# A change to a kernel

A Trainium2 kernel in raw Bass. Each change is traced through the code before it is run; then its result is given, and at the end why.

## The inputs

From the reference program:

~~~python
D_MODEL = 1024
BATCH = 1
SEQ = 2048
DEPTH = 1
D_MIX = D_MODEL
GLA_WIDTH = D_MIX // 2
GLA_HEADS = 4
GLA_DV = GLA_WIDTH // GLA_HEADS
GLA_DK = GLA_DV // 2
GLA_KW = GLA_HEADS * GLA_DK
GLA_GATE_RANK = 16
GLA_GATE_NORM = 16.0
SSD_WIDTH = D_MIX - GLA_WIDTH
SSD_HEADDIM = 64
SSD_HEADS = SSD_WIDTH // SSD_HEADDIM
SSD_GROUPS = 2
SSD_HPG = SSD_HEADS // SSD_GROUPS
SSD_STATE = 128
SSD_CONV = 4
SSD_CONV_CH = SSD_WIDTH + 2 * SSD_GROUPS * SSD_STATE
CHUNK = 64
IN_SPLITS = [GLA_KW, GLA_KW, GLA_WIDTH, GLA_WIDTH, GLA_GATE_RANK,
             SSD_WIDTH, SSD_CONV_CH, SSD_HEADS]
D_IN = sum(IN_SPLITS)
N_EXPERTS = 32
TOP_K = 4
D_FF = D_MODEL
SWIGLU_LIMIT = 7.0
SWIGLU_ALPHA = 1.702
EPS = 1e-6
GROUP_EPS = 1e-5
kernel_name = "hymba_gla_ssd_moe_block"
_drawn_inputs = setup_inputs
def setup_inputs(seed: int = 0) -> dict:
    key = jax.random.key(seed)
    ks = jax.random.split(key, 24)
    f32 = jnp.float32
    def nrm(k, shape, fan_in):
        return jax.random.normal(k, shape, f32) * (fan_in ** -0.5)
    def gain(k, shape):
        return 1.0 + 0.02 * jax.random.normal(k, shape, f32)
    dt = jnp.exp(jax.random.uniform(ks[9], (DEPTH, SSD_HEADS), f32, math.log(1e-3), math.log(1e-1)))
    return {
        "x": jax.random.normal(ks[0], (BATCH, SEQ, D_MODEL), f32),
        "norm_mix_w": gain(ks[1], (DEPTH, D_MODEL)),
        "w_in": nrm(ks[2], (DEPTH, D_MODEL, D_IN), D_MODEL),
        "gla_w_alpha_up": nrm(ks[3], (DEPTH, GLA_GATE_RANK, GLA_KW), GLA_GATE_RANK),
        "gla_b_alpha": 0.1 * jax.random.normal(ks[4], (DEPTH, GLA_KW), f32) + 2.0,
        "gla_norm_w": gain(ks[5], (DEPTH, GLA_WIDTH)),
        "ssd_conv_w": nrm(ks[6], (DEPTH, SSD_CONV, SSD_CONV_CH), SSD_CONV),
        "ssd_conv_b": 0.02 * jax.random.normal(ks[7], (DEPTH, SSD_CONV_CH), f32),
        "ssd_dt_bias": dt + jnp.log(-jnp.expm1(-dt)),
        "ssd_A_log": jnp.log(jax.random.uniform(ks[10], (DEPTH, SSD_HEADS), f32, 1.0, 16.0)),
        "ssd_D": gain(ks[11], (DEPTH, SSD_HEADS)),
        "ssd_norm_w": gain(ks[12], (DEPTH, SSD_WIDTH)),
        "w_out": nrm(ks[13], (DEPTH, D_MIX, D_MODEL), D_MIX),
        "norm_ffn_w": gain(ks[14], (DEPTH, D_MODEL)),
        "router_w": nrm(ks[15], (DEPTH, D_MODEL, N_EXPERTS), D_MODEL),
        "router_b": 0.01 * jax.random.normal(ks[16], (DEPTH, N_EXPERTS), f32),
        "moe_w_gate": nrm(ks[17], (DEPTH, N_EXPERTS, D_MODEL, D_FF), D_MODEL),
        "moe_b_gate": 0.02 * jax.random.normal(ks[18], (DEPTH, N_EXPERTS, D_FF), f32),
        "moe_w_up": nrm(ks[19], (DEPTH, N_EXPERTS, D_MODEL, D_FF), D_MODEL),
        "moe_b_up": 0.02 * jax.random.normal(ks[20], (DEPTH, N_EXPERTS, D_FF), f32),
        "moe_w_down": nrm(ks[21], (DEPTH, N_EXPERTS, D_FF, D_MODEL), D_FF),
        "moe_b_down": 0.02 * jax.random.normal(ks[22], (DEPTH, N_EXPERTS, D_MODEL), f32),
        "final_norm_w": gain(ks[23], (D_MODEL,)),
    }
def setup_inputs(seed=0):
    import zlib
    import numpy as np
    out = dict(_drawn_inputs(seed))
    spreads = {}
    factors = {'gla_norm_w': 2.925,
     'moe_b_gate': 7.698,
     'moe_b_up': 8.0,
     'moe_b_down': 7.262,
     'final_norm_w': 2.91}
    for name, (base, spread) in spreads.items():
        noise = np.random.default_rng([zlib.crc32(name.encode()), seed]).standard_normal(out[name].shape)
        drawn = base * np.exp(spread * noise) if base else spread * noise
        out[name] = __import__('jax').numpy.asarray(drawn.astype(out[name].dtype))
    for name, factor in factors.items():
        out[name] = (out[name] * factor).astype(out[name].dtype)
    return out
~~~

## The kernel

This version passes the check below. Parts that the changes do not touch are left out, as marked.

~~~python
from contextlib import ExitStack
import math
import numpy as np
import concourse.bass as bass
from concourse import mybir
ALU = mybir.AluOpType
ACT = mybir.ActivationFunctionType
F32 = mybir.dt.float32
I32 = mybir.dt.int32
U32 = mybir.dt.uint32
BF16 = mybir.dt.bfloat16
F32R = mybir.dt.float32r
# ... lines 13 to 16 left out
TILES = SEQ // P
# ... lines 18 to 29 left out
PAIRS = TILES // 2
# ... lines 31 to 115 left out
def build(nc, x, columns, shared, moe_cols, w_in, gla_w_alpha_up, w_out, router_w, moe_w_gate, moe_w_up, moe_w_down, final_norm_w, out):
    with ExitStack() as ctx:
# ... lines 118 to 272 left out
        def after(eng, step, n):
# ... lines 274 to 276 left out
            eng.wait_ge(S[s], n * len(STEPS[s]) + (i + 1))
# ... lines 278 to 280 left out
        a_uh, v_ul, pe_un = sem("a_uh"), sem("v_ul"), sem("pe_un")
        d_un, d_st = ([sem(f"{n}{s}") for s in range(4)] for n in ("d_un", "d_st"))
# ... lines 283 to 302 left out
        d_fin, d_out = ([sem(f"{n}{b}") for b in range(k)] for n, k in (("d_fin", BUFS), ("d_out", PAIRS - BUFS + 1)))
# ... lines 304 to 306 left out
        N_CONST = 4
        POOL_SETUP, DVE_SETUP, ACT_SETUP = 14, 14, 1
        def parameters_ready(eng):
            eng.wait_ge(d_const, 16 * N_CONST)
            eng.wait_ge(setup_p, POOL_SETUP)
            eng.wait_ge(setup_v, DVE_SETUP)
        def rounds(eng, body):
            for at in range(3):
                body(at, at)
            with eng.Fori(3, PAIRS - 2) as s:
                body(s, 3)
            for at in range(PAIRS - 2, PAIRS):
                body(at, at)
        def parts(at):
            return at >= 1, at >= 2, at < PAIRS - 1, at + 2 < PAIRS
        def kind(n):
            return [("x", 0, O_XBC), ("x", 0, O_XBC + 256), ("x", 0, O_XBC + 512), ("x", 0, O_XBC + 768),
                    ("in", 0, O_QK), ("in", 4, O_QK), ("in", 0, O_V), ("in", 4, O_V), ("in", 0, O_G), ("in", 4, O_G),
                    ("in", 0, O_Z), ("in", 4, O_Z), ("out", 0, 0), ("out", 4, 0), ("out", 0, HALF), ("out", 4, HALF)][n]
        def released(eng, s, n, at):
            if n < 4:
                after(eng, ("pe_x.x0", "pe_x.x1", "pe_x.x2", "pe_x.x3")[n], s)
            elif n % 2:
                after(eng, {5: "pe_in.qb", 7: "pe_in.vb", 9: "pe_in.gb", 11: "pe_in.zb", 13: "pe_op.b0", 15: "pe_op.b1"}[n],
                      s - 1 if n > 11 else s)
# ... lines 332 to 338 stand in the diff
            return n > 2 * P
        def rows_of(n):
            return [(r, o, min(w, n - o)) for r, (o, w) in enumerate(ROWS) if r < 2 or wide(n)]
        def width(r, n):
            return min(ROWS[r][1], n - ROWS[r][0])
        def unit_out(q):
            if q >= 8:
                return yT[:, 2 * (q - 8):2 * (q - 8) + 2, :], bd[:, 2 * (q - 8):2 * (q - 8) + 2]
            return (ubuf, bgu[:, KD + q - 1:KD + q + 1]) if q % 2 else (gbuf, bgu[:, q:q + 2])
        def last_chunks(eng):
            return [eng.value_load(tot[0:1, c:c + 1], min_val=c + 1, max_val=CHUNKS) for c in range(KINDS)]
        def chunk_loops(eng, last, chunk, after_wide):
            for c, n in enumerate(SIZES):
                with eng.Fori(last[c - 1] if c else 0, last[c]) as i:
                    chunk(i, n)
                if wide(n) and not wide(SIZES[c + 1]):
                    n_wide = last[c]
                    after_wide(n_wide)
            return n_wide, last[-1]
        def expert_of(eng, i):
            return eng.value_load(sched[0:1, bass.ds(i, 1)], min_val=0, max_val=E - 1)
        @block.sync
        def _(sp):
            sp.dma_start(xin[:, :], x[0, 0:P, :]).then_inc(d_x, 16)
            sp.dma_start(xres[:, 1, :], x[0, P:2 * P, :]).then_inc(d_x1, 16)
            small = [
                (cols[:, :], columns),
                (shr[:, :], shared[0].partition_broadcast(P)),
                (w_up[0:RANK, :], gla_w_alpha_up[0]),
                (rw[:, :, :], router_w[0].rearrange("(k p) e -> p k e", p=P)),
            ]
            assert len(small) == N_CONST
            for dst, src in small:
                sp.dma_start(dst, src).then_inc(d_const, 16)
            wv = w_in[0].rearrange("(k p) n -> p k n", p=P)
            ov = w_out[0].rearrange("(k p) n -> p k n", p=P)
            sp.dma_start(wsm[:, :, 0:RANK], wv[:, :, O_A:O_A + RANK]).then_inc(d_wsm, 16)
            sp.dma_start(wsm[:, :, RANK:], wv[:, :, O_DT:O_DT + SH]).then_inc(d_wsm, 16)
# ... lines 377 to 402 stand in the diff
                released(sp, PAIRS - 1, n, PAIRS - 1)
                sp.dma_start(u2[:, n % 4, :, :].bitcast(F32), split_d[n]).then_inc(d_un[n % 4], 16)
            def residual(p, t):
                after(sp, "pe_th.th2", (p - 1) * 2 + t)
                sp.wait_ge(d_h2[t], p * 16)
                sp.dma_start(xres[:, t, :], x[0, bass.ds((p * 2 + t) * P, P), :]).then_inc(d_xres[t], 16)
            def sum_out(p, t):
                sp.dma_start(xacc_d[bass.ds((p * 2 + t) * P, P), :], xres[:, t, :]).then_inc(d_x2[t], 16)
            def h2_out(p, t):
                after(sp, "act_h2.h2", p * 2 + t)
                sp.dma_start(h2_d[bass.ds((p * 2 + t) * P, P), :], xres[:, t, :]).then_inc(d_h2[t], 16)
            def load(e, q):
                w = moe_w_down if q >= 8 else (moe_w_gate, moe_w_up)[q % 2]
                c = (q - 8 if q >= 8 else q // 2) * UC
                v_ = w[0].rearrange("e (k p) f -> p (e k) f", p=P)
                sp.dma_start(raw[:, q % RING, :, :], v_[:, bass.ds(e * KD, KD), c:c + UC]).then_inc(d_raw[q % RING], 16)
            for n in range(4):
# ... lines 420 to 450 stand in the diff
            last_unit(15)
            end = PAIRS - 1
            after(sp, "dve_x2.a1", end - 1)
            sum_out(end - 1, 0)
            after(sp, "dve_x2.b1", end - 1)
            sum_out(end - 1, 1)
            h2_out(end - 1, 0)
            h2_out(end - 1, 1)
            residual(end, 0)
            residual(end, 1)
            after(sp, "dve_xz.a1", 0)
            sum_out(end, 0)
            h2_out(end, 0)
            after(sp, "dve_xz.b1", 0)
            sum_out(end, 1)
            h2_out(end, 1)
            after(sp, "pe_rk.rank", TILES - 1)
            after(sp, "act_rt.exp", TILES - 1)
            sp.dma_start(mcols[:, :, :].rearrange("p e c -> p (e c)"), moe_cols).then_inc(d_mcols, 16)
            sp.wait_ge(tiles_known, 1)
            for t in range(2):
                sp.wait_ge(d_slots[t], 8 * TOPK * TILES)
            row = sp.value_load(sched[1:2, 0:1], min_val=0, max_val=SLOTS - 3 * P)
            sp.dma_start(tab[:, :, :], tab_d[bass.ds(row, 3 * P), :].rearrange("(b p) two -> p b two", p=P)).then_inc(d_tab0, 16)
# ... lines 475 to 507 left out
            def rows_done(p):
                for t in (2 * p, 2 * p + 1):
                    sp.wait_ge(f_dve, t + (1 if p < 4 else 3))
                    sp.dma_start(out[0, t * P:(t + 1) * P, :], rows_of_tile(t)).then_inc(d_out[min(p, PAIRS - BUFS)], 16)
# ... lines 512 to 527 left out
            for p in range(3, PAIRS):
                rows_done(p)
            for b in range(PAIRS - BUFS):
                sp.wait_ge(d_out[b], 32)
            sp.wait_ge(d_out[PAIRS - BUFS], 32 * BUFS)
            sp.wait_ge(d_last, 32)
        @block.gpsimd
        def _(pool):
# ... lines 536 to 608 left out
            def body(s, at):
                rec, post, tx, more = parts(at)
                q = s - 2
                n = (3, 7, 13)[at] if at < 3 else s * 10 - (9 if at == PAIRS - 1 else 8)
                if post:
# ... lines 614 to 617 left out
                n = n + (3 if at >= 3 else 2 if post else 0)
# ... lines 619 to 625 left out
                if post:
# ... lines 627 to 752 left out
            for p in range(PAIRS):
# ... lines 754 to 756 left out
            roots(TILES, 2, TILES + 1, 2 * PAIRS + 1)
            for b in range(PAIRS - BUFS):
                pool.wait_ge(d_out[b], 32)
            pool.wait_ge(d_out[PAIRS - BUFS], 32 * BUFS)
# ... lines 761 to 767 left out
        def _(act):
# ... lines 769 to 776 left out
                    if t == 0:
                        act.wait_ge(d_spare, 32)
                    else:
                        after(act, "pe_tx.tx", 1)
                else:
                    after(act, "pe_th.th2", (p - 1) * 2 + t)
                    act.wait_ge(d_h2[t], p * 16)
                act.dma_start(xres[:, t, :], x[0, bass.ds((p * 2 + t) * P, P), :]).then_inc(d_xres[t], 16)
            def sum_out(p, t):
                act.dma_start(xacc_d[bass.ds((p * 2 + t) * P, P), :], xres[:, t, :]).then_inc(d_x2[t], 16)
            def h2_out(p, t):
                after(act, "act_h2.h2", p * 2 + t)
                act.dma_start(h2_d[bass.ds((p * 2 + t) * P, P), :], xres[:, t, :]).then_inc(d_h2[t], 16)
            def norm_sq(j):
                second = isinstance(j, int) and j == 1
                if second:
                    act.wait_ge(d_x1, 16)
                elif isinstance(j, int) and j == 0:
                    act.wait_ge(d_x, 16)
                else:
                    act.wait_ge(d_x, j * 16)
                src = xres[:, 1, :] if second else xin[:, :]
                done(act.activation(junk[:, :], src, ACT.Square, scale=1.0 / 32.0, accum_out=st[:, 0:1]), "act_norm.sq")
            def norm_xn(j):
# ... lines 801 to 811 stand in the diff
                if not (isinstance(s, int) and s == 0):
                    after(act, "pe_in.zb", s - 1)
                copy(hhi[:, :, :], hraw[:, :, :], "act_h.hi")
            def pair_cols(ap, n):
                return ap.rearrange("p (k i) -> p k i", k=n)
            def x_out(s, n):
                after(act, f"pe_x.x{n}", s)
                copy(xT[:, 2 * n:2 * n + 2, TAPS - 1:], pair_cols(pp[n % 2][:, :], 2), f"act_x.x{n}")
            def rows_out(s, name, t, dst):
                after(act, f"pe_in.{name}", s)
                copy(dst, pp[t][:, :], f"act_in.{name}")
            def decays(r):
                after(act, "pe_rec.seg", r)
                after(act, "dve_s.ds", r - 1)
                done(act.activation(e16[:, :], p_e16, ACT.Exp), "act_rec.e16")
                after(act, "dve_xw.xw", r - 1)
                done(act.activation(elt[:, :, :].rearrange("p h i -> p (h i)"), seg[:, :], ACT.Exp), "act_rec.elt")
                after(act, "pe_rec.cum", r)
                after(act, "dve_g.dg", r - 1)
                done(act.activation(eb[:, :, :], p_eb.rearrange("p (a b) -> p a b", a=2), ACT.Exp,
                                    scale=1.0 / GATE_NORM), "act_rec.eb")
                after(act, "pe_gst.gst", r - 1)
                after(act, "dve_y.y2", r - 1)
                done(act.activation(e1[:, :], pg[:, 0:KW], ACT.Exp, scale=1.0 / GATE_NORM), "act_rec.e1")
# ... lines 836 to 857 left out
            def ssd_squares(r):
                after(act, "dve_y.y", r)
                after(act, "p_rs.rstd", r - 1)
                for g in range(SG):
                    c = act.activation(junk[:, g * 256:(g + 1) * 256], yb[:, g * 256:(g + 1) * 256], ACT.Square,
                                       scale=1.0 / 16.0, accum_out=sts[:, g:g + 1])
                done(c, "act_sqs.sqs")
            def sum_sq(j, t):
                done(act.activation(junk[:, :], xres[:, t, :], ACT.Square, scale=1.0 / 32.0,
                                    accum_out=sto[:, t:t + 1]), "act_sq.sq")
            def h2_of(p, t):
                after(act, "p_out.rstd", p * 2 + t)
                act.wait_ge(d_x2[t], p * 16 + 16)
                done(act.activation(xres[:, t, :], xres[:, t, :], ACT.Copy, scale=sto[:, 2 + t:3 + t]), "act_h2.h2")
            def mixed_hi(u, t, before):
                after(act, "dve_mt.mT", u)
                after(act, "pe_op.b1", before)
                copy(mhi[:, t, :], mT[:, :, :].rearrange("p k i -> p (k i)"), "act_mh.mh")
            def gates(j):
                after(act, "dve_rt.neg", j)
                after(act, "dve_gate.gate", j - 1)
                done(act.activation(ex[:, :], top[:, 0:TOPK], ACT.Exp, bias=neg[:, 0:1],
                                    accum_out=exs[:, 0:1]), "act_rt.exp")
            def body(s, at):
# ... lines 882 to 888 stand in the diff
                    sum_out(q, 0)
                    sum_sq(q * 2, 0)
                    after(act, "act_sq.sq", q * 2)
                    after(act, "dve_x2.b1", q)
                    sum_out(q, 1)
                    sum_sq(q * 2 + 1, 1)
                after(act, "dve_cv.carry", p)
                x_out(s, 0)
                if post:
                    for t in range(2):
                        h2_of(q, t)
                        h2_out(q, t)
                x_out(s, 1)
# ... lines 902 to 913 stand in the diff
                    if post:
                        after(act, "act_sq.sq", q * 2 + 1)
                    elif rec:
                        after(act, "act_sqs.sqs", a - 2)
                    norm_sq(a + 3)
                x_out(s, 3)
                if tx:
                    norm_xn(a + 3)
                if rec:
                    residual(p, 0, not post)
                after(act, "dve_sp.dtb", s)
                done(act.activation(dtl[:, :, :], dt0[:, :, :], ACT.Abs), "act_sp.ad")
                after(act, "act_sp.ad", s)
                done(act.activation(dtl[:, :, :], dtl[:, :, :], ACT.Exp, scale=-1.0), "act_sp.ed")
                after(act, "dve_sp.zb", s)
                done(act.activation(zl[:, :, :], zb[:, :, :], ACT.Abs), "act_sp.az")
# ... lines 930 to 937 stand in the diff
                    gates(q * 2)
                if rec:
                    tok_out(b)
                    if tx:
                        after(act, "act_norm.sq", a + 3)
# ... lines 943 to 954 stand in the diff
                done(act.activation(zl[:, :, :], zl[:, :, :], ACT.Ln, bias=1.0), "act_sp.lz")
                if rec:
# ... lines 957 to 963 stand in the diff
                    x_in(a + 4)
                after(act, "pe_rec.out", b)
                rows_out(s, "vb", 1, v[:, 1, :])
# ... lines 967 to 973 stand in the diff
                        after(act, "act_sqs.sqs", b)
                    else:
                        after(act, "act_norm.sq", a + 3)
                    norm_sq(a + 4)
                if post:
                    gates(q * 2 + 1)
# ... lines 980 to 1000 stand in the diff
                    copy(smT[0:SMALL, :], pm[0:SMALL, 0:PW], "act_sm.sm")
                after(act, "dve_y.y", a - 2)
                rows_out(s, "za", 0, gz[:, 0, 1, :])
# ... lines 1004 to 1011 stand in the diff
                    after(act, "act_sqs.sqs", b)
# ... lines 1013 to 1020 stand in the diff
                after(act, "act_sqg.sqg", a)
                ssd_squares(a)
            norm_sq(0)
            norm_xn(0)
# ... lines 1025 to 1035 stand in the diff
            act.activation(aneg, aneg, ACT.Exp).then_inc(setup_a, 1)
            after(act, "act_norm.sq", 1)
            norm_sq(2)
            norm_xn(2)
            rounds(act, body)
            end, z = PAIRS - 1, TILES - 1
            after(act, "act_sqs.sqs", z - 1)
            after(act, "dve_x2.a1", end - 1)
            sum_sq(z - 3, 0)
            after(act, "act_sq.sq", z - 3)
            after(act, "dve_x2.b1", end - 1)
            sum_sq(z - 2, 1)
            mixed_hi(z - 1, 0, end - 1)
            decays(z)
            tok_out(z)
            h2_of(end - 1, 0)
            qk_out(z)
            h2_of(end - 1, 1)
            after(act, "act_sq.sq", z - 2)
            gla_squares(z)
            after(act, "act_sqg.sqg", z)
            ssd_squares(z)
            mixed_hi(z, 1, end - 1)
            after(act, "act_sqs.sqs", z)
            after(act, "dve_xz.a1", 0)
            sum_sq(z - 1, 0)
            gates(z - 3)
            h2_of(end, 0)
            gates(z - 2)
# ... lines 1065 to 1068 left out
            gates(z - 1)
            gates(z)
# ... lines 1071 to 1152 left out
        def _(dve):
            def set_(inst):
                inst.then_inc(setup_v, 1)
            set_(dve.memset(gst[:, :, :], 0.0))
            set_(dve.memset(sst[:, :], 0.0))
            set_(dve.memset(xT[:, :, :], 0.0))
            set_(dve.memset(exs[:, :], 0.0))
            set_(dve.memset(qT[:, :, :], 0.0))
            dve.wait_ge(setup_p, POOL_SETUP)
            dve.wait_ge(d_const, 16 * N_CONST)
            set_(dve.tensor_copy(iota_e[:, :], iot[:, 0:E]))
            set_(dve.tensor_copy(tokf[:, :], iot[:, E + 1:E + 2]))
            set_(dve.tensor_copy(pcol[:, :], iot[:, E + 1:E + 2]))
            set_(dve.tensor_scalar(m_mid[:, :], m_le[:, :], mid2[:, 0:1], None, ALU.subtract))
            dve.wait_ge(setup_v, 9)
            set_(dve.tensor_scalar(cbase[:, :], iota_e[:, :], float(STRIDE), -1.0, ALU.mult, ALU.add))
            set_(dve.tensor_scalar(slotf[:, 0:1], tokf[:, :], float(SEQ), None, ALU.add))
            dve.wait_ge(setup_v, 11)
            set_(dve.tensor_copy(spare[:, 0:1], slotf[:, 0:1]))
            set_(dve.memset(spare[:, 1:2], 0))
            set_(dve.memset(pm[:, :], 0.0))
            def tt(out_, a, b, op, step):
                done(dve.tensor_tensor(out_, a, b, op), step)
            def heads(ap8, n, w):
                return ap8.unsqueeze(2).to_broadcast([P, n, w])
            def over(ap, n):
# ... lines 1179 to 1186 stand in the diff
                after(dve, "pe_tx.tx", j)
                for b in range(2):
                    c = dve.tensor_tensor(hraw[:, 4 * b:4 * b + 4, half * P:(half + 1) * P], v3(tp[:, b * HALF:(b + 1) * HALF], 4),
                                          heads(nw[:, 4 * b:4 * b + 4], 4, P), ALU.mult)
                done(c, "dve_hT.hT")
            def h_lo(s):
                after(dve, "act_h.hi", s)
                tt(hlo[:, :, :], hraw[:, :, :], hhi[:, :, :].bitcast(F32), ALU.subtract, "dve_h.lo")
            def taps(s, tap):
                for k in range(KD):
                    src = xT[:, k, TAPS - 1 - tap:TAPS - 1 - tap + PW]
                    w = cw[:, TAPS - 1 - tap, k:k + 1]
                    if tap == 0:
                        c = dve.tensor_scalar(cv[:, k, :], src, w, cb_[:, k:k + 1], ALU.mult, ALU.add)
                    else:
                        c = dve.scalar_tensor_tensor(out=cv[:, k, :], in0=src, scalar=w, in1=cv[:, k, :],
                                                     op0=ALU.mult, op1=ALU.add)
                done(c, f"dve_cv.c{tap}")
                after(dve, f"dve_cv.c{tap}", s)
            def mix_gla(r, b, s):
                after(dve, "p_rg.rstd", r)
                after(dve, "act_gz.gz", s)
                after(dve, "pe_tm.tm", r - 1)
                for h in range(GH):
                    hs = slice(h * DV, (h + 1) * DV)
# ... lines 1212 to 1335 left out
                tt(hot[:, :, :], over(iota_e[:, :], TOPK), heads(idxf[:, 0:TOPK], TOPK, E), ALU.is_equal, R + "hot")
                after(dve, R + "hot", j)
                done(dve.tensor_reduce(mask[:, :], hot[:, :, :].rearrange("p k e -> p e k"),
                                       mybir.AxisListType.X, ALU.add), R + "mask")
            def gate(q, t):
                j = q * 2 + t
                after(dve, "act_rt.exp", j)
                done(dve.reciprocal(exs[:, 1:2], exs[:, 0:1]), "dve_gate.rs")
                after(dve, "dve_gate.rs", j)
                done(dve.tensor_scalar(pair[:, t, :, 1], ex[:, :], exs[:, 1:2], None, ALU.mult), "dve_gate.gate")
            def place(q, t):
                j = q * 2 + t
                R = "dve_pos."
                after(dve, "pe_rk.rank", j)
                tt(pos[:, :], p_pre, cbase[:, :], ALU.add, R + "pos")
                after(dve, R + "pos", j)
                tt(hp[:, :, :], hot[:, :, :], over(pos[:, :], TOPK), ALU.mult, R + "hp")
                after(dve, R + "hp", j)
                done(dve.tensor_reduce(slotf[:, :], hp[:, :, :], mybir.AxisListType.X, ALU.add), R + "slotf")
                after(dve, R + "slotf", j)
                done(dve.tensor_copy(sloti[:, t, :], slotf[:, :]), R + "sloti")
                tt(cbase[:, :], p_cnt, cbase[:, :], ALU.add, R + "cnt")
                after(dve, "dve_rt.tok", j)
                done(dve.tensor_scalar(tokf[:, :], tokf[:, :], float(P), None, ALU.add), R + "tokn")
            def body(s, at):
# ... lines 1361 to 1367 stand in the diff
                if tx:
                    after(dve, "pe_sm.sm", s)
                    after(dve, "dve_h.lo", s)
                    h_rows(a + 2, 0)
                if rec:
# ... lines 1373 to 1391 stand in the diff
                    if post:
                        after(dve, "pe_lg.lg", q * 2)
                    mixed_T(a - 2)
                if post:
# ... lines 1396 to 1409 stand in the diff
                if post:
                    h2_T(q * 2 + 1, a - 2)
                    place(q, 0)
                ramps(a, 0, s)
                if rec:
                    mix_ssd(b)
                after(dve, "act_x.x3", s)
                if rec:
                    after(dve, "pe_ssd.inter", b)
                taps(s, 0)
                if tx:
                    h_rows(a + 3, 1)
                if rec:
# ... lines 1423 to 1434 stand in the diff
                    if post:
                        after(dve, "pe_lg.lg", q * 2 + 1)
                    after(dve, "dve_ml.ml", a - 2)
                    mixed_T(b)
                if post:
# ... lines 1440 to 1462 stand in the diff
                        after(dve, ("pe_op.a0", "pe_op.b0")[t], p)
                        add_out(t, 0, ("dve_x2.a0", "dve_x2.b0")[t], t)
                ssd_y(a, 0, s)
                ssd_decay(a)
                if post:
                    place(q, 1)
                if rec:
                    for t in range(2):
# ... lines 1471 to 1481 stand in the diff
            rounds(dve, body)
            def last_h2T(j, t):
                after(dve, "pe_th.th2", j)
                if j < z - 1:
                    after(dve, "pe_sm.sm", end)
                    after(dve, "act_h.hi", end)
                    after(dve, "dve_h.lo", end)
                else:
                    after(dve, "pe_lg.lg", j - 2)
                done(turned(fw, hraw[:, :, t * P:(t + 1) * P]), "dve_th.h2T")
            steps = [0]
            def step(inst):
                inst.then_inc(sched_step, 1)
                steps[0] += 1
                dve.wait_ge(sched_step, steps[0])
            end, z = PAIRS - 1, TILES - 1
            mix_ssd(z - 1)
            ssd_add(z - 1)
            ramps(z, 1, end)
            after(dve, "dve_ml.ml", z - 2)
            mixed_T(z - 1)
            mixed_lo(z - 1, 0)
            qkv(z, 1, end)
            ssd_in(z, 1)
# ... lines 1506 to 1686 left out
                    if not final and (q in (7, 8) or q == 9 and wide(n)):
                        x_lo(i + 1, q - 7, n)
            _, i = chunk_loops(dve, last, chunk, lambda i: None)
            n = SIZES[-1]
            chunk(i, n, True)
            dve.wait_ge(p_tabm, i + 1)
            for r, _, w in rows_of(n):
                dve.wait_ge(pe_y[r], i + 2)
                dve.wait_ge(d_g[r], i * 16 + 32)
                dve.wait_ge(d_sc[r], i * 16 + 32)
                from_ = acc[:, 0, :, :].rearrange("p b n -> p (b n)") if r else tpm[:, :]
                dve.scalar_tensor_tensor(out=ybuf[0:w, r, :], in0=from_[0:w, :], scalar=tabm[0:w, r, 1:2].bitcast(F32),
                                         in1=xg[r][0:w, :], op0=ALU.mult, op1=ALU.add).then_inc(f_dve, 1)
            for p in range(4, PAIRS):
                scaled_rows(p)
            dve.wait_ge(f_pool, 2 * PAIRS + 2)
            for r, _, w in rows_of(n):
                k = 3 * TILES + 4 + r
                dve.scalar_tensor_tensor(out=ybuf[0:w, r, :], in0=ybuf[0:w, r, :], scalar=fst[0:w, k:k + 1],
                                         in1=fnw[0:w, :], op0=ALU.mult, op1=ALU.mult).then_inc(f_dve, 1)
        @block.tensor
        def _(pe):
            def transposes(blocks, src, step, rows=P):
                for b in range(blocks):
# ... lines 1711 to 1718 stand in the diff
                    landed(pe, s, n)
            def unit_of(n, k):
                return (u2[:, n % 4, c, :].rearrange("p (k n) -> p k n", k=k) for c in range(2))
            def x_piece(s, n, at):
                ready(s, n, at)
                wh, wl = unit_of(n, KD)
                for c in range(2):
                    for k in range(KD):
                        for w_, h_ in ((wh, hhi), (wh, hlo), (wl, hhi)):
                            m = pe.matmul(pp[n % 2][:, c * PW:(c + 1) * PW], w_[:, k, c * P:(c + 1) * P], h_[:, k, :],
                                          start=(k == 0 and w_ is wh and h_ is hhi), stop=(k == KD - 1 and w_ is wl))
                done(m, f"pe_x.x{n}")
            def rows_of_unit(n, t, th, tl):
                q = n % 2
                wh, wl = unit_of(n, 4)
                for k in range(4):
                    for h_, w_ in ((th, wh), (th, wl), (tl, wh)):
                        m = pe.matmul(pp[t][:, :], h_[:, 4 * q + k, :], w_[:, k, :],
                                      start=(q == 0 and k == 0 and h_ is th and w_ is wh),
                                      stop=(q == 1 and k == 3 and h_ is tl))
                return m
            def of_h(t):
                return (h_[:, :, t * P:(t + 1) * P] for h_ in (hhi, hlo))
            def of_m(t):
# ... lines 1743 to 1844 left out
            def body(s, at):
                rec, post, tx, more = parts(at)
# ... lines 1847 to 1849 left out
                if post:
                    after(pe, "dve_x2.a1", q)
                elif rec:
# ... lines 1853 to 1863 left out
                if post:
                    after(pe, "dve_x2.b1", q)
                elif rec:
# ... lines 1867 to 1874 left out
                if post:
# ... lines 1876 to 1882 left out
                if rec:
                    if post:
# ... lines 1885 to 1906 left out
                if post:
# ... lines 1908 to 1913 left out
                if rec:
                    after(pe, "dve_mt.mT", a - 2)
                    cv_turned(1, p)
                    if post:
# ... lines 1918 to 1923 left out
                if post:
# ... lines 1925 to 1929 left out
                if tx:
                    after(pe, "act_norm.xn", a + 3)
                    if post:
                        after(pe, "dve_th.h2T", q * 2 + 1)
                    elif rec:
# ... lines 1935 to 1941 left out
                if post:
                    after(pe, "dve_pos.cnt", q * 2)
                elif rec:
# ... lines 1945 to 1947 left out
                if post:
# ... lines 1949 to 1965 left out
                if tx:
                    if post:
# ... lines 1968 to 1976 left out
                elif post:
# ... lines 1978 to 1985 left out
                if post:
# ... lines 1987 to 2004 left out
            def out_part(t, c, part):
                n = 12 + 2 * c + part // 2
                q = n % 2
                if part % 2 == 0:
                    ready(PAIRS, n, PAIRS)
# ... lines 2010 to 2020 left out
            end, z = PAIRS - 1, TILES - 1
# ... lines 2022 to 2219 left out
~~~

## The check

Each version is built for the chip and then run in the instruction-level simulator with its race detector on. The run must end, and the outputs must be finite and agree with the reference within bounds. A version can fail by a data race, a semaphore race, a deadlock, NaN or inf, wrong values, a read of memory that it has not written, or a refusal by the build. The simulator fills memory that was never written with NaN and refuses most reads of bytes that still belong to an earlier tile. The race detector takes semaphore waits and drains, with what follows from them, as order. Queue order serves between TensorE's matmuls and transposes, except in the row-tile case below; on another engine it does not order a compute instruction's write after an earlier compute instruction's read, whatever the distance. It also counts as data races, when nothing orders them, two engines on one PSUM bank and 32-partition quadrant, reads included; two matmuls from different row tiles of one tiling mode into one bank and quadrant; and two Pool instructions in which different Q7 cores both read or both write the same 16 partitions, the cores being counted from each operand's start partition. A wait on an engine's compute instruction covers its earlier compute instructions. Most reads of SBUF or PSUM bytes last written under another tensor's name are refused, padding included.

## Change 1, to the kernel above

~~~diff
--- before.py
+++ after.py
@@ -332,7 +332,11 @@
             else:
                 eng.wait_ge(pe_un, s * 6 + (n // 2 - 3) if at else n // 2 - 1)
         def stored(eng, n):
-            eng.wait_ge(d_st[n % 4], 16 * (n // 4 + 1))
+            eng.wait_ge(d_st[n % 4], 16 * (1, 3, 4, 2)[n // 4])
+        def split_at(s, n):
+            return s == 0 and n < 12 or s == 1 or s == 2 and 4 <= n < 12
+        def splits(s, n):
+            return (n, 12 + n, 24 + n)[s] + 1
         def landed(eng, s, n):
             eng.wait_ge(d_un[n % 4], s * 64 + (16 * (n // 4) - 48))
         def wide(n):
@@ -377,26 +381,28 @@
             def raw_unit(s, n, at):
                 if n >= 4:
                     released(sp, s, n - 4, at)
-                    stored(sp, n - 4)
+                    if s == 1 and n < 8 or s == 2 and n >= 8:
+                        stored(sp, n - 4)
+                elif s == 1:
+                    released(sp, 0, n + 8, 0)
                 m, k, c = kind(n)
                 dst = uraw[:, n % 4, 1, :].rearrange("p (k n) -> p k n", k=KD if m == "x" else 4)
                 w = ov if m == "out" else wv
                 cols_ = slice(c, c + (256 if m == "x" else HALF))
                 sp.dma_start(dst, w[:, k:k + (KD if m == "x" else 4), cols_]).then_inc((d_un if at else d_ru)[n % 4], 16)
-            def store_unit(n):
-                sp.wait_ge(v_ul, n + 1)
+            def store_unit(s, n):
+                sp.wait_ge(v_ul, splits(s, n))
                 sp.dma_start(split_d[n], u2[:, n % 4, :, :].bitcast(F32)).then_inc(d_st[n % 4], 16)
             def unit(s, n, at):
                 if n >= 4:
                     released(sp, s, n - 4, at)
-                elif at == 1:
-                    released(sp, 0, n + 8, 0)
-                    stored(sp, n + 8)
+                    if at == 2:
+                        stored(sp, n - 4)
                 else:
                     released(sp, s - 1, n + 12, at - 1)
                     if at == 2:
                         stored(sp, n + 12)
-                if at == 1 or at == 2 and n >= 12:
+                if at == 2:
                     stored(sp, n)
                 sp.dma_start(u2[:, n % 4, :, :].bitcast(F32), split_d[n]).then_inc(d_un[n % 4], 16)
             def last_unit(n):
@@ -420,31 +426,45 @@
                 raw_unit(0, n, 0)
             def body(s, at):
                 if at == 0:
+                    for n in range(4, 12):
+                        raw_unit(0, n, 0)
                     for n in range(3):
-                        store_unit(n)
-                    raw_unit(0, 4, 0)
-                    store_unit(3)
-                    raw_unit(0, 5, 0)
-                    for n in range(6, 12):
-                        raw_unit(0, n, 0)
-                        store_unit(n - 2)
-                    store_unit(10)
+                        raw_unit(1, n, 1)
                 elif at == 1:
-                    for n in range(3, 12):
-                        unit(1, n, 1)
-                    raw_unit(1, 12, 1)
-                    for n in range(13, 16):
+                    raw_unit(1, 3, 1)
+                    store_unit(1, 0)
+                    store_unit(1, 1)
+                    raw_unit(1, 4, 1)
+                    store_unit(1, 2)
+                    raw_unit(1, 5, 1)
+                    store_unit(1, 3)
+                    for n in range(6, 14):
                         raw_unit(1, n, 1)
-                        store_unit(n - 1)
+                    for n in range(14, 16):
+                        store_unit(1, n - 2)
+                        raw_unit(1, n, 1)
+                    store_unit(1, 14)
+                    unit(2, 0, 2)
+                    store_unit(1, 15)
+                    unit(2, 1, 2)
+                    unit(2, 2, 2)
+                elif at == 2:
+                    unit(2, 3, 2)
+                    for n in range(4, 12):
+                        raw_unit(2, n, 2)
+                        if n >= 6:
+                            store_unit(2, n - 2)
+                    for n in range(12, 16):
+                        unit(2, n, 2)
+                        if n < 14:
+                            store_unit(2, n - 2)
                 else:
                     for n in range(3, 16):
                         unit(s, n, at)
-                if at + 1 < PAIRS:
+                if 2 <= at < PAIRS - 1:
                     for n in range(3):
                         unit(s + 1, n, at + 1)
-                        if at < 2 and n == 0:
-                            store_unit((11, 15)[at])
-                else:
+                if at == PAIRS - 1:
                     for n in range(12, 15):
                         last_unit(n)
             rounds(sp, body)
@@ -801,11 +821,11 @@
                 after(act, "p_norm.rstd", j)
                 rows = xres[:, 1, :] if isinstance(j, int) and j == 1 else xin[:, :]
                 done(act.activation(rows, rows, ACT.Copy, scale=st[:, 1:2]), "act_norm.xn")
-            def unit_hi(n):
-                if n < 12:
+            def unit_hi(s, n):
+                if s == 0:
                     act.wait_ge(d_ru[n % 4], n // 4 * 16 + 16)
                 else:
-                    landed(act, 1, n)
+                    landed(act, s, n)
                 act.activation(u2[:, n % 4, 0, :], uraw[:, n % 4, 1, :], ACT.Copy).then_inc(a_uh, 1)
             def h_hi(s):
                 after(act, "dve_hT.hT", s * 2 + 1)
@@ -882,7 +902,7 @@
                 rec, post, tx, more = parts(at)
                 q, p = s - 2, s - 1
                 a, b = s * 2, s * 2 - 1
-                split = at == 0
+                split = at < 3
                 if post:
                     after(act, "act_sqs.sqs", a - 2)
                     after(act, "dve_x2.a1", q)
@@ -902,12 +922,12 @@
                 if tx:
                     x_in(a + 3)
                 if split:
-                    unit_hi(4)
+                    unit_hi(s, 4)
                 if rec:
                     decays(b)
                 x_out(s, 2)
                 if split:
-                    unit_hi(5)
+                    unit_hi(s, 5)
                 if rec:
                     qk_out(b)
                 if tx:
@@ -930,8 +950,9 @@
                 after(act, "act_sp.az", s)
                 done(act.activation(zl[:, :, :], zl[:, :, :], ACT.Exp, scale=-1.0), "act_sp.ez")
                 if split:
-                    unit_hi(6)
-                    unit_hi(7)
+                    unit_hi(s, 6)
+                if at == 0:
+                    unit_hi(s, 7)
                 if rec:
                     mixed_hi(a - 2, 0, q)
                 if post:
@@ -943,12 +964,14 @@
                     else:
                         after(act, "act_sq.sq", q * 2 + 1)
                     gla_squares(b)
+                    if split:
+                        unit_hi(s, 7)
                 after(act, "dve_rec.ks", a - 2)
                 rows_out(s, "qa", 0, qk[:, 0, :])
                 after(act, "dve_rec.ks", b)
                 rows_out(s, "qb", 1, qk[:, 1, :])
                 if split:
-                    unit_hi(8)
+                    unit_hi(s, 8)
                 after(act, "act_sp.ed", s)
                 done(act.activation(dtl[:, :, :], dtl[:, :, :], ACT.Ln, bias=1.0), "act_sp.ld")
                 after(act, "act_sp.ez", s)
@@ -957,7 +980,7 @@
                     after(act, "act_sqg.sqg", b)
                     ssd_squares(b)
                 if split:
-                    unit_hi(9)
+                    unit_hi(s, 9)
                 after(act, "pe_rec.out", a - 2)
                 rows_out(s, "va", 0, v[:, 0, :])
                 if more:
@@ -967,7 +990,7 @@
                 if rec:
                     residual(p, 1, not post)
                 if split:
-                    unit_hi(10)
+                    unit_hi(s, 10)
                 decays(a)
                 if more:
                     if rec:
@@ -980,21 +1003,21 @@
                 if more:
                     norm_xn(a + 4)
                 if split:
-                    unit_hi(11)
+                    unit_hi(s, 11)
                 after(act, "dve_mix.gla", a - 2)
                 rows_out(s, "ga", 0, gz[:, 0, 0, :])
                 after(act, "dve_mix.gla", b)
                 rows_out(s, "gb", 1, gz[:, 1, 0, :])
-                if at == 1:
-                    unit_hi(12)
+                if at < 2:
+                    unit_hi(*((1, 0), (1, 12))[at])
                 if rec:
                     mixed_hi(b, 1, q)
                 qk_out(a)
                 after(act, "dve_cv.c3", s)
                 cvf = cv[:, :, :].rearrange("p k i -> p (k i)")
                 done(act.activation(cvf, cvf, ACT.Silu), "act_cv.silu")
-                if at == 1:
-                    unit_hi(13)
+                if at < 2:
+                    unit_hi(*((1, 1), (1, 13))[at])
                 if tx:
                     after(act, "pe_sm.sm", s + 1)
                     after(act, "pe_zz.tdt", s)
@@ -1004,8 +1027,8 @@
                 after(act, "dve_y.y", b)
                 rows_out(s, "zb", 1, gz[:, 1, 1, :])
                 tok_out(a)
-                if at == 1:
-                    unit_hi(14)
+                if at < 2:
+                    unit_hi(*((1, 2), (1, 14))[at])
                 if more:
                     after(act, "act_norm.sq", a + 4)
                 elif rec:
@@ -1013,8 +1036,8 @@
                 gla_squares(a)
                 if tx:
                     h_hi(s + 1)
-                if at == 1:
-                    unit_hi(15)
+                if at < 2:
+                    unit_hi(*((1, 3), (1, 15))[at])
                 after(act, "act_in.zb", s)
                 gzf = gz[:, :, :, :].rearrange("p a b n -> p (a b n)")
                 done(act.activation(gzf, gzf, ACT.Silu), "act_gz.gz")
@@ -1025,11 +1048,11 @@
             after(act, "act_norm.sq", 0)
             norm_sq(1)
             norm_xn(1)
-            unit_hi(0)
+            unit_hi(0, 0)
             x_in(2)
             h_hi(0)
             for n in range(1, 4):
-                unit_hi(n)
+                unit_hi(0, n)
             parameters_ready(act)
             after(act, "pe_sm.sm", 0)
             copy(smT[0:SMALL, :], pm[0:SMALL, 0:PW], "act_sm.sm")
@@ -1179,8 +1202,8 @@
                 return ap.unsqueeze(1).to_broadcast([P, n, ap.shape[-1]])
             def v3(ap, n):
                 return ap.rearrange("p (n w) -> p n w", n=n)
-            def unit_lo(n):
-                dve.wait_ge(a_uh, n + 1)
+            def unit_lo(s, n):
+                dve.wait_ge(a_uh, splits(s, n))
                 dve.tensor_tensor(u2[:, n % 4, 1, :], uraw[:, n % 4, 1, :], u2[:, n % 4, 0, :].bitcast(F32),
                                   ALU.subtract).then_inc(v_ul, 1)
             def h_rows(j, half):
@@ -1361,7 +1384,7 @@
                 rec, post, tx, more = parts(at)
                 q, p = s - 2, s - 1
                 a, b = s * 2, s * 2 - 1
-                split = at == 0
+                split = at < 3
                 if rec:
                     ramps(b, 1, p)
                     mix_ssd(a - 2)
@@ -1373,19 +1396,25 @@
                     ssd_add(a - 2)
                 if post:
                     h2_T(q * 2, q * 2 + 1)
-                if split:
-                    unit_lo(4)
-                    unit_lo(5)
+                if at == 0:
+                    unit_lo(s, 4)
+                    unit_lo(s, 5)
                 if rec:
                     qkv(b, 1, p)
                     gla_decay(b)
                     gla_add(b)
+                    if split:
+                        unit_lo(s, 4)
                 dt_zb(s)
-                if split:
-                    unit_lo(6)
-                    unit_lo(7)
+                if at == 0:
+                    unit_lo(s, 6)
+                    unit_lo(s, 7)
+                elif split:
+                    unit_lo(s, 5)
                 if rec:
                     masked(b)
+                    if split:
+                        unit_lo(s, 6)
                 if post:
                     route(q, 0)
                 if rec:
@@ -1396,14 +1425,16 @@
                     gate(q, 0)
                 if rec:
                     mixed_lo(a - 2, 0)
+                    if split:
+                        unit_lo(s, 7)
                     ssd_in(b, 1)
                     ssd_w(b)
                     mix_gla(b, 1, p)
                 if split:
-                    unit_lo(8)
+                    unit_lo(s, 8)
                 dt_la(s)
                 if split:
-                    unit_lo(9)
+                    unit_lo(s, 9)
                 if rec:
                     ssd_y(b, 1, p)
                     ssd_decay(b)
@@ -1423,12 +1454,12 @@
                     ssd_add(b)
                 taps(s, 1)
                 if split:
-                    unit_lo(10)
+                    unit_lo(s, 10)
                 taps(s, 2)
                 qkv(a, 0, s)
                 gla_decay(a)
                 if split:
-                    unit_lo(11)
+                    unit_lo(s, 11)
                 if post:
                     route(q, 1)
                 if rec:
@@ -1440,23 +1471,23 @@
                     gate(q, 1)
                 taps(s, 3)
                 done(dve.tensor_copy(xT[:, :, 0:TAPS - 1], xT[:, :, PW:]), "dve_cv.carry")
-                if at == 1:
-                    unit_lo(12)
+                if at < 2:
+                    unit_lo(*((1, 0), (1, 12))[at])
                 if rec:
                     mixed_lo(b, 1)
                 gla_add(a)
                 masked(a)
-                if at == 1:
-                    unit_lo(13)
+                if at < 2:
+                    unit_lo(*((1, 1), (1, 13))[at])
                 ssd_in(a, 0)
                 ssd_w(a)
-                if at == 1:
-                    unit_lo(14)
+                if at < 2:
+                    unit_lo(*((1, 2), (1, 14))[at])
                 if tx:
                     h_lo(s + 1)
                 mix_gla(a, 0, s)
-                if at == 1:
-                    unit_lo(15)
+                if at < 2:
+                    unit_lo(*((1, 3), (1, 15))[at])
                 if rec:
                     for t in range(2):
                         dve.wait_ge(d_xres[t], p * 16 + 16)
@@ -1471,11 +1502,11 @@
                         after(dve, ("pe_op.a1", "pe_op.b1")[t], p)
                         add_out(t, 1, ("dve_x2.a1", "dve_x2.b1")[t], t)
             h_rows(0, 0)
-            unit_lo(0)
+            unit_lo(0, 0)
             h_rows(1, 1)
             h_lo(0)
             for n in range(1, 4):
-                unit_lo(n)
+                unit_lo(0, n)
             dve.wait_ge(setup_a, ACT_SETUP)
             dve.tensor_scalar(aneg, aneg, -1.0, None, ALU.mult).then_inc(setup_a, 1)
             dve.wait_ge(setup_a, 2)
@@ -1711,8 +1742,8 @@
                     i = pe.transpose(tp[:, b * P:(b + 1) * P], src(b), ident[:, :])
                 done(i, step)
             def ready(s, n, at):
-                if at == 0 or at == 1 and n >= 12:
-                    pe.wait_ge(v_ul, n + 1)
+                if split_at(at, n):
+                    pe.wait_ge(v_ul, splits(at, n))
                 elif at == PAIRS:
                     pe.wait_ge(d_un[n % 4], 64 * (PAIRS - 1) + 16)
                 else:
~~~

### Trace

1. Hunks in order.
 - `stored`, `split_at`, `splits`: new thresholds for `d_st`, `v_ul`, `a_uh`.
 - SP `raw_unit`, `store_unit`, `unit`: waits by round; buffers `uraw`/`u2` (4 slots), DRAM `split_d`; semaphores `d_un`, `d_ru`, `d_st`.
 - SP `body`: round 0 loads raw 4..11 and raw (1,0..2); round 1 loads all its units raw; round 2 loads 4..11 raw.
 - ACT `unit_hi(s, n)`, with `split = at < 3` and calls at more places; unit 7 moves into the `rec` branch after round 0.
 - DVE `unit_lo(s, n)`, likewise; units 4 to 7 are spread out when `rec` holds.
 - PE `ready`: waits on `v_ul` for every split unit.

2. Split counts. `splits` gives (0,0..11) = 1..12, (1,0..15) = 13..28, (2,4..11) = 29..36. ACT and DVE program order at round 0 is 0..11 and then (1,0..3). At round 1 it is 4..11 and then 12..15. At round 2 it is 4..11. Both lists are monotone: on DVE at round 1 the order is 4, 5, 6, 7, 8, 9, 10, 11. The constants agree.

3. `stored`, factors (1,3,4,2). Slot 0 is stored in the order (1,0), (1,12), (2,4), (2,8), so counts 16, 32, 48, 64 go with n//4 = 0, 3, 1, 2. This matches. Is each store ordered against the next on the same semaphore? `raw_unit(1, 4)` waits `stored(0)`, `unit(2, 0, 2)` waits `stored(12)`, and `raw_unit(2, 8)` waits `stored(4)`. It closes.

4. `d_un`. Rounds 1 and 2 each give four DMAs per slot, as `landed` expects: `landed(act,1,0)` = 64-48 = 16, `landed(act,2,4)` = 128+16-48 = 96, `landed(pe,2,12)` = 128. The last round still reaches 64*7, plus 16 for `last_unit`. The count holds.

5. Slot reuse. Raw (1,0) goes over (0,8): `released(sp, 0, 8, 0)` is `pe_un` >= 3, and (0,8) is no longer stored, so no store wait is owed. Raw (1,8) goes over (1,4), which is not stored in round 1. Raw (2,8) goes over (2,4), which is stored and waited for. Unit (2,12) goes over (2,8): `stored(8)` is 64 on slot 0, and store 8 is issued after raw 10, before unit 12. Unit (2,15) needs store 11, issued after unit 13. For round 3, `split_d[4..11]` has been waited for on SP through those same lines. No overlap is found.

6. Does SP block itself? In round 1, raw 4 waits for store 0, issued just before; raw 6 and raw 7 wait for stores 2 and 3, both issued. `unit(2,1,2)` waits for store 13, issued before raw 15. In round 2, raw 11 waits for store 7, issued after raw 9. No SP wait names a later SP instruction.

7. The new ACT-DVE handshakes. `unit_lo(s, n)` does `dve.wait_ge(a_uh, splits(s, n))`, so DVE stops until ACT has reached `unit_hi(s, n)`. The interleaving therefore has to agree between the two queues.
 - Round 0 tail: ACT `unit_hi(1,0)` follows the `gb` rows, and DVE `unit_lo(1,0)` follows `taps(s, 3)`. ACT's later `cv` Silu needs `dve_cv.c3`, which DVE signals before that `unit_lo`. Fine.
 - `unit_lo(1,3)` follows `mix_gla(a, 0, s)`, which waits for `act_gz.gz`; ACT does `unit_hi(1,3)` before `act_gz.gz`. Fine.

8. Round 1, `s = 1`, `rec` true, `post` false, `a = 2`, `b = 1`.
 - Unit 4: ACT performs it before `decays(b)`, while DVE waits for it after `gla_add(b)`. ACT is ahead. Whether PE reaches the state update of `b` before it needs unit 4 lies in PE lines left out.
 - Unit 7: ACT performs it after `mixed_hi(a-2, 0, q)` and `gla_squares(b)`; DVE waits for it after `mixed_lo(a - 2, 0)`, which consumes `mhi`. The orders agree so far as printed.
 - Unit 8: ACT performs it after the `qb` rows, while DVE waits for it after `mix_gla(b, 1, p)`. The `gla_squares(b)` that feeds `p_rg.rstd` is earlier on ACT.

9. Unit 9 in the same round. ACT's order is
 `after(act, "act_sqg.sqg", b)`, `ssd_squares(b)`, then `if split: unit_hi(s, 9)`.
 `ssd_squares(r)` begins with `after(act, "dve_y.y", r)`, here r = 1. DVE's order is `dt_la(s)`, `if split: unit_lo(s, 9)`, then `if rec: ssd_y(b, 1, p)`.
 Is `dve_y.y` of token tile 1 signalled before that `unit_lo`? The body of `ssd_y` is left out, but the printed calls locate the step. `ssd_squares` squares `yb` after `dve_y.y`, and its result feeds the `p_rs` root, which by its name serves `mix_ssd`. DVE calls `ssd_y(b, 1, p)` before `mix_ssd(b)`, and in round 0 it calls only `ssd_y(a, 0, s)` for tile 0. The calls for tile 1 that precede unit 9 are `ramps`, `qkv`, `gla_decay`, `gla_add`, `masked`, `ssd_in`, `ssd_w` and `mix_gla`, which by name prepare inputs or belong to the GLA half. So the SSD output of tile 1 comes from `ssd_y(1, 1, 0)`, after the wait.

10. The cycle with numbers. DVE waits for `a_uh` >= `splits(1, 9)` = 22. ACT has issued twelve splits of round 0, four of (1,0..3) and (1,4..8), which is 21. The 22nd is `unit_hi(1, 9)`, behind ACT's wait for `dve_y.y` of tile 1, and that step is behind DVE's wait for 22. Could ACT run `unit_hi(1,9)` early? The Trainium skill's PSUM page says that the ScalarE and VectorE queues are strict FIFO, so neither engine passes its blocked instruction. No other engine increments `a_uh` in the printed code.

11. Why the previous version escaped: `split` was `at == 0`, where `rec` is false, so ACT had no `ssd_squares(b)` before unit 9 and DVE no `ssd_y(b)` after it. The enlarged `split` makes both branches active together at rounds 1 and 2. Units 4 to 7 were re-placed for `rec`, but unit 9 was left where it was.

12. Remaining places. `unit_hi(10)` and `unit_hi(11)` come later on both queues, past the block. `ready` uses `split_at(at, n)` with at = 3 or more falling through to the old waits, and at = 8 taking the `PAIRS` branch. Operands of the split instructions are unchanged in engine and memory.

13. Ranking. Slot reuse, store counts and landing counts close. The ACT-DVE cycle at unit 9 of round 1 depends on no timing, and no output can be written before it. Its one unprinted link is that `ssd_y` signals `dve_y.y`, which the surrounding calls strongly support. The forecast is a hang in round 1.

Verdict before the run: it deadlocks (chance of passing: 5 in 100).

### Result

The version deadlocked.

~~~text
DeadlockException: Deadlock detected!
simulate(): machine quiescent with 9 timeline(s) still parked — deadlock:
  Core 0: ACT waits for DVE, DVE waits for ACT.
  The program has branches, so an instruction said to be still to come may never run.
  Core 0: ACT is stuck at I-3525 (EventSemaphore, just before kernel.py:882): dve_y (Sem132) is 4 and must be >= 8. DVE I-6564 (TensorTensor, kernel.py:1198) would add 1, but comes 1 instruction after I-6562, where DVE is stuck; 43 more instructions would add to it.
  Core 0: DVE is stuck at I-6562 (TensorTensor, kernel.py:1207): a_uh (Sem162) is 21 and must be >= 22. ACT I-3529 (Activation, kernel.py:829) would add 1, but comes 3 instructions after I-3525, where ACT is stuck; 14 more instructions would add to it.
  Core 0: SP is stuck at I-115 (DMACopy, kernel.py:392): pe_in (Sem111) is 10 and must be >= 12. PE I-11033 (Matmult, kernel.py:1767) would add 1, but comes 14 instructions after I-11018, where PE is stuck; 37 more instructions would add to it.
  Core 0: PL is stuck at I-1702 (EventSemaphore, just before kernel.py:580): act_sqs (Sem126) is 1 and must be >= 2. ACT I-3527 (Activation, kernel.py:882) would add 1, but comes 2 instructions after I-3525, where ACT is stuck; 10 more instructions would add to it.
  Core 0: PE is stuck at I-11018 (EventSemaphore, just before kernel.py:1797): dve_y (Sem132) is 4 and mus
~~~

## Trying a fix

Steps 9 and 10 found it: ACT (`dve_y` 4, needs 8) sits in `ssd_squares(b)`, before `unit_hi(s, 9)`; DVE needs `a_uh` 22, has 21. Split first on ACT. Step 12 missed round 2's twin: `gates(q * 2 + 1)` precedes `unit_hi(s, 11)`, while `route(q, 1)`, likely signalling `dve_rt.neg`, follows `unit_lo(s, 11)`.

~~~diff
--- before.py
+++ after.py
@@ -977,9 +977,9 @@
                 after(act, "act_sp.ez", s)
                 done(act.activation(zl[:, :, :], zl[:, :, :], ACT.Ln, bias=1.0), "act_sp.lz")
+                if split:
+                    unit_hi(s, 9)
                 if rec:
                     after(act, "act_sqg.sqg", b)
                     ssd_squares(b)
-                if split:
-                    unit_hi(s, 9)
                 after(act, "pe_rec.out", a - 2)
                 rows_out(s, "va", 0, v[:, 0, :])
@@ -999,10 +999,10 @@
                         after(act, "act_norm.sq", a + 3)
                     norm_sq(a + 4)
+                if split:
+                    unit_hi(s, 11)
                 if post:
                     gates(q * 2 + 1)
                 if more:
                     norm_xn(a + 4)
-                if split:
-                    unit_hi(s, 11)
                 after(act, "dve_mix.gla", a - 2)
                 rows_out(s, "ga", 0, gz[:, 0, 0, :])
~~~

ACT now supplies units 9 and 11 before it waits for DVE work that follows their `unit_lo`. The raw loads need `pe_in.qb` and `pe_in.vb`, which ACT has already awaited, plus, in round 2, stores of units whose splits come earlier. The order of splits, and so every `a_uh` and `v_ul` count, is unchanged. The remaining risk is a cycle through left-out PE or Pool lines in round 2, or a race that the deadlock hid. Chance of passing: 80 in 100.

The patched version passed the check.

The run confirms that round 1 ends and that the patched version passes; it was not run on a chip. The patch cures the cycle at unit 9 and keeps the splitting in rounds 0 to 2. ACT's `ssd_squares(b)` in rounds 1 and 2 now waits for raw unit 9 to land, and `gates(q * 2 + 1)` in round 2 for raw unit 11. No run tested the second hunk alone, and its link from `route` to `dve_rt.neg` guesses at left-out lines.

## Why change 1 failed

The rule is that neither engine passes the blocked head of its queue; the Trainium skill's PSUM page says that the ScalarE and VectorE queues are strict FIFO. Before the change, `split = at == 0` kept the splits of units 9 and 11 out of every round with `rec` or `post`. A chip would hang too, since both waits are on real semaphores.

The trace in hindsight. Steps 9 and 10 decided it. Step 9 rested on the left-out body of `ssd_y`; the result supports that link, as the next addition to `dve_y` stands just past DVE's stop.

Step 12 is doubtful where it sets units 10 and 11 "past the block". Unit 10 holds, but unit 11 in round 2 likely closes a second cycle: ACT has `gates(1)` before `unit_hi(2, 11)`, and DVE has `unit_lo(2, 11)`, which needs `a_uh` >= 36, before `route(0, 1)`. The start of `route` is left out, and no run shows this cycle. The patched version does not have it.

Step 8's doubt about PE and unit 4 is settled for round 1: DVE stopped only at unit 9, so it had passed `gla_add(b)` and `unit_lo(1, 4)`.

To carry over. When paired per-unit steps on two in-order engines are enabled in rounds with more work, check each pair against every wait ahead of it on both queues, in each newly enabled round, and continue after the first cycle is found.
